# A change to a kernel

A Trainium2 kernel in raw Bass. Each change is traced through the code before it is run; then its result is given, and at the end why.

## The inputs

From the reference program:

~~~python
D_MODEL = 1024
BATCH = 1
SEQ = 256
DEPTH = 1
CHUNK = 64
Q_BLOCK = 128
MIX_WIDTH = D_MODEL
POOL_WIDTH = MIX_WIDTH // 2
POOL_WINDOWS = (2, 4, 8, 16)
POOL_GROUPS = len(POOL_WINDOWS)
POOL_GROUP_DIM = POOL_WIDTH // POOL_GROUPS
ATTN_WIDTH = MIX_WIDTH - POOL_WIDTH
DIFF_HEAD_DIM = 64
V_HEAD_DIM = 2 * DIFF_HEAD_DIM
N_DIFF_HEADS = ATTN_WIDTH // V_HEAD_DIM
IN_WIDTH = POOL_WIDTH + 3 * ATTN_WIDTH
D_FF = 2816
CONV_WIDTH = 3
ROPE_THETA = 10000.0
EPS = 1e-6
D_MIX = 2 * D_MODEL
SSD_WIDTH = D_MIX // 2
SSD_HEAD_DIM = 64
SSD_HEADS = SSD_WIDTH // SSD_HEAD_DIM
SSD_GROUPS = 2
SSD_STATE = 128
SSD_CONV = 4
SSD_XBC = SSD_WIDTH + 2 * SSD_GROUPS * SSD_STATE
ML_WIDTH = D_MIX - SSD_WIDTH
ML_HEADS = 8
ML_HEAD_DIM = ML_WIDTH // ML_HEADS
ML_CONV = 4
IN_COLS = (SSD_WIDTH + SSD_XBC + SSD_HEADS) + (4 * ML_WIDTH + 2 * ML_HEADS)
MOE_GROUPS = 4
EXPERTS_PER_GROUP = 8
N_EXPERTS = MOE_GROUPS * EXPERTS_PER_GROUP
TOP_K = 2
D_EXPERT = D_MODEL // 2
STAB_INIT = -1e30
def setup_inputs(seed=0):
    out = dict(first_inputs(seed))
    for name, value in second_inputs(seed + 1).items():
        if name != "x":
            out[name + "_2"] = value
    return out
def setup_inputs(seed=0):
    import zlib
    import numpy as np
    out = dict(_drawn_inputs(seed))
    spreads = {}
    factors = {'lambda_k2': 4.926,
     'conv_b': 2.695,
     'ml_conv_b_2': 3.43,
     'ml_i_bias_2': 64.0,
     'ml_norm_w_2': 12.517,
     'router_e_b_2': 24.151,
     'norm_f_w_2': 8.023,
     'lambda_q1': 3.803,
     'ssd_conv_b_2': 4.544,
     'ssd_norm_w_2': 4.34,
     'norm2_w_2': 3.085,
     'router_g_b_2': 5.183}
    for name, (base, spread) in spreads.items():
        noise = np.random.default_rng([zlib.crc32(name.encode()), seed]).standard_normal(out[name].shape)
        drawn = base * np.exp(spread * noise) if base else spread * noise
        out[name] = __import__('jax').numpy.asarray(drawn.astype(out[name].dtype))
    for name, factor in factors.items():
        out[name] = (out[name] * factor).astype(out[name].dtype)
    return out
~~~

## The kernel

This version passes the check below. Parts that the changes do not touch are left out, as marked.

~~~python
from contextlib import ExitStack
import numpy as np
import concourse.bass as bass
from concourse import mybir
P = 128
T = 2
S = 256
D = 1024
ALU = mybir.AluOpType
ACT = mybir.ActivationFunctionType
F32 = mybir.dt.float32
F32R = mybir.dt.float32r
I32 = mybir.dt.int32
AX = mybir.AxisListType.X
EPS = 1e-6
# ... lines 16 to 53 left out
def constants():
# ... lines 55 to 77 left out
    pool = np.zeros((P, 4, 384), np.float32)
    t = np.arange(S)
    for g, w in enumerate((2, 4, 8, 16)):
# ... lines 81 to 84 left out
    return c, pool.reshape(P, 1536)
# ... lines 86 to 89 left out
HALF_C = ((0, 128), (128, 384))
def numbered(names):
    return {n: i + 1 for i, n in enumerate(names)}
COL = numbered([(s, j) for s in ("mix", "attn", "ffn", "n1", "ssd0", "ssd1", "ml0", "ml1", "n2")
                for j in range(4 if s in ("mix", "ffn", "n1", "n2") else 2)])
# ... lines 95 to 102 stand in the diff
P_ROUTE = numbered(["counts", "gates"])
HROW = numbered(["mix", "ffn", "n1", "n2"])
TOK0 = numbered(["q", "k", "v", "p", "z0", "z1", "v0", "v1", "o0", "o1", "wm0", "wm1", "we0", "we1"])
MLS = [4, 5, 4, 5, 4, 5, 4, 4]
# ... lines 107 to 110 left out
FT0 = numbered([("up", g) for g in range(NG)] + [("xbc", c) for c in range(6)]
               + [(n, c) for c in range(4) for n in ("mq", "mk")])
CVT = numbered([("xbc", c, f) for c in range(6) for f in range(2)]
               + [(n, c, f) for c in range(4) for n in ("mq", "mk") for f in range(2)])
def piece_list():
    names = [(n, kh) for n in ("q", "k", "v", "p") for kh in range(2)]
    names += [("wo", c, kh) for kh in range(2) for c in range(2)]
# ... lines 118 to 130 left out
PI = {n: i for i, n in enumerate(PIECES)}
# ... lines 132 to 160 left out
        self.sem, self.n = sem, 0
    def up(self):
        self.n += 1
        return self.sem
def bc(ap, *shape):
    return ap.broadcast_to(list(shape))
def build(nc, a, out):
    ctx = ExitStack()
    with ctx:
        def sb(name, *shape, dt=F32):
            return ctx.enter_context(nc.sbuf_tensor(name, [P, *shape], dt))
        def sem(name):
            return ctx.enter_context(nc.semaphore("s_" + name))
        raw = [sb(f"raw{i}", PC) for i in range(RAW)]
        WH = [sb(f"WH{i}", PC, dt=F32R) for i in range(HL)]
        WL = [sb(f"WL{i}", PC, dt=F32R) for i in range(HL)]
        HTH, HTL = sb("HTH", 8, S, dt=F32R), sb("HTL", 8, S, dt=F32R)
        MXH, MXL = sb("MXH", 8, S, dt=F32R), sb("MXL", 8, S, dt=F32R)
        wsh, wsl = sb("wsh", 288, dt=F32R), sb("wsl", 288, dt=F32R)
        cn = sb("cn", NCN)
        pt = sb("pt", NPT)
        br = sb("br", NBR)
        X = sb("X", T, D)
# ... lines 184 to 190 stand in the diff
        def big(at, *shape):
            n = int(np.prod(shape))
            v = BIG[:, at:at + n]
            if len(shape) == 2:
# ... lines 195 to 201 left out
            return pt[:, PT[name] + i:PT[name] + i + n]
        def brow(name, n):
            return br[:, BR[name]:BR[name] + n]
        smat = [2]
# ... lines 206 to 212 stand in the diff
        lm = small(6)
        mx, nm, sums, rc, cc, esq = small(4), small(8), small(16), small(2), small(2), small(8)
        os_, orr = small(8), small(8)
        G = small(64).rearrange("p (t c) -> p t c", t=T)
        LE = small(64).rearrange("p (t c) -> p t c", t=T)
        DTv, AL = (small(n).rearrange("p (t c) -> p t c", t=T) for n in (32, 48))
# ... lines 219 to 225 stand in the diff
        ZZ, XBCT, XS, VV = big(0, T, D), big(2048, 12, S), big(5120, T, D), big(7168, T, D)
        pool_a = BIG[:, 9216:10752]
        pool_w = BIG[:, 10752:11264].rearrange("p (g c) -> p g c", g=4)
        ang, kk, kc = (XBCT[:, 0, 64 * i:64 * i + 64].rearrange("p (t f) -> p t f", t=T) for i in range(3))
        sin, cos = (XBCT[:, 1, 64 * i:64 * i + 64].rearrange("p (t f) -> p t f", t=T) for i in range(2))
        QKR = ZZ
        RT8 = XS.rearrange("p t (i s) -> p (t i) s", s=S)
# ... lines 233 to 239 left out
        CB = TMP[:, :, 0:384]
# ... lines 241 to 245 left out
        EE = [big(9216 + 768 + 384 * i, 384) for i in range(3)]
        OG = XBCT[:, 0:8, :].rearrange("p (t a) b -> p t (a b)", t=T)
# ... lines 248 to 250 left out
        YM = XS
# ... lines 252 to 278 left out
        YACC = [big(8 * NS + 512 * NT * i, NT, 512) for i in range(2)]
# ... lines 280 to 289 left out
        def heads4(v, t, g):
            return v[:, t, g * 512:(g + 1) * 512].rearrange("p (h c) -> p h c", h=4)
# ... lines 292 to 302 left out
        p_used, p_cols, p_tok0, p_rt, p_score, p_pmean, p_pmix, p_prob, p_av, p_ft0, p_sp, p_spT, p_cb, p_xsT, p_cum = (
            sem("p_" + n) for n in ("used", "cols", "tok0", "rt", "score", "pmean", "pmix", "prob", "av", "ft0", "sp",
                                    "spT", "cb", "xsT", "cum"))
        p_seg, p_y, p_mld, p_mls, p_mlT, p_mlv, p_route, p_gat, p_selT, p_hidT, p_back = (
# ... lines 307 to 310 left out
        a_cvi, a_cvs, a_cth, a_whs, a_sptv, a_ln, a_aexp, a_zs, a_xsc, a_sege, a_vv, a_og, a_gsq, a_emx, a_stc, a_ogt, \
            a_nexp, a_csq, a_cum = (sem("a_" + n) for n in ("cvi", "cvs", "cth", "whs", "sptv", "ln", "aexp", "zs", "xsc",
                                                     "sege", "vv", "og", "gsq", "emx", "stc", "ogt", "nexp", "csq", "cum"))
        a_route, a_xst, a_selT, a_xch, a_sg, a_hih, a_tmpc, a_yh = (
            sem("a_" + n) for n in ("route", "xst", "selT", "xch", "sg", "hih", "tmpc", "yh"))
        v_wl, v_ms, v_h0, v_coll, v_ang, v_ropm, v_rope, v_lam, v_nm, v_rec, v_sm, v_pml, v_ors, v_on, \
# ... lines 317 to 328 stand in the diff
            def load_piece(i, src):
                if i >= RAW:
                    if is_whole(i - RAW):
                        e.wait_ge(p_used, i - RAW + 1)
# ... lines 333 to 339 left out
            for t in range(T):
                e.dma_start(X[:, t, :], a["x"][t * P:(t + 1) * P, :]).then_inc(d_x[t], 16)
# ... lines 342 to 344 left out
            e.dma_start(sm[:, 0:2].bitcast(I32), a["positions"]).then_inc(d_pos, 16)
# ... lines 346 to 349 left out
            e.dma_start(gb, a["norm_final_g"].partition_broadcast(P)).then_inc(d_gb, 16)
# ... lines 351 to 353 left out
            e.wait_ge(p_cols, COL["ml1", 1])
            e.dma_start(iota, a["iota"].partition_broadcast(P)).then_inc(d_iota, 16)
            e.wait_ge(a_sq, SQ["n2", 1])
            e.dma_start(wr_raw, a["wrt"]).then_inc(d_wrt, 16)
            e.wait_ge(v_route, V_ROUTE["h2l"])
            e.dma_start(gbf, a["norm_f_w_2"].partition_broadcast(P)).then_inc(d_gbf, 16)
# ... lines 360 to 389 left out
            for t in range(T):
                e.wait_ge(v_fo, t + 1)
                e.dma_start(out[t * P:(t + 1) * P, :], X[:, t, :]).then_inc(d_out, 16)
            e.wait_ge(d_out, 16 * T)
        def scalar(e):
            own = Count(own_a)
            def split(i):
                if i >= HL:
                    e.wait_ge(p_used, i - HL + 1 if not is_whole(i - HL) else i - 2 * HL + 1)
                e.wait_ge(d_raw[i % RAW], 16 * (i // RAW + 1))
                e.activation(WH[i % HL][:, :], raw[i % RAW][:, :], ACT.Copy).then_inc(a_wh, 1)
            def squares(name, sem_x, x0):
                for t in range(T):
# ... lines 403 to 405 left out
                    e.activation(cvf, X[:, t, :], ACT.Square, accum_out=ss[:, t:t + 1]).then_inc(a_sq, 1)
            def row1(name):
                e.wait_ge(g_rstd, RSTD[name, 1])
                e.activation(H[:, 1, :], X[:, 1, :], ACT.Copy, scale=rs[:, 1:2]).then_inc(a_h1, 1)
# ... lines 410 to 416 left out
            def evac(name, t, piece):
                if t == 0:
                    e.wait_ge(p_tok0, TOK0[name])
                else:
                    e.wait_ge(p_used, piece + 1)
            e.dma_start(br[:, :], a["br"].partition_broadcast(P)).then_inc(d_br, 16)
# ... lines 423 to 498 left out
            for t in range(T):
                e.activation(sqv[t], bank[t][:, :], ACT.Square).then_inc(a_osq, 1)
# ... lines 501 to 508 left out
            for g in range(NG + 1):
                if g < NG:
                    split(PI["gate", g] + 2)
                    split(PI["val", g] + 2)
                    for f in range(2):
# ... lines 514 to 529 left out
                        e.activation(MXH[:, 2 * (g % 2) + f, :], ub[:, 1, :], ACT.Copy).then_inc(a_uph, 1)
# ... lines 531 to 537 left out
            def conv(kind, c, banks, between=None):
                cw, cb, n = (("ssd_conv_w_2", "ssd_conv_b_2", 12) if kind == "xbc"
                             else ("ml_conv_w_2", "ml_conv_b_2", 16))
                for f in range(2):
# ... lines 542 to 546 left out
                    elif kind != "xbc" and k > 14:
                        e.wait_ge(v_qk, k - 14)
# ... lines 549 to 560 left out
                    e.wait_ge(v_cvt, k)
# ... lines 562 to 565 left out
            for c in range(6):
                if c == 3:
                    e.wait_ge(d_wsm, 16)
                    e.activation(wsh[:, 0:256], ws_raw, ACT.Copy).then_inc(a_whs, 1)
                if c == 5:
                    e.wait_ge(p_sp, 1)
                    e.activation(TMP[0:32, 0, 0:256], bank[0][0:32, 0:256], ACT.Copy).then_inc(a_sptv, 1)
                conv("xbc", c, (6, 7) if c % 2 else (4, 5))
            e.wait_ge(v_lem, 1)
# ... lines 575 to 578 left out
            def z_job(c):
                for kh in range(2):
                    split(PI[f"z{c}", kh] + 2)
                for t in range(T):
                    evac(f"z{c}", t, PI[f"z{c}", 1])
                    e.activation(ZZ[:, t, c * 512:(c + 1) * 512], bank[6 + t][:, :], ACT.Silu).then_inc(a_zs, 1)
            z_job(0)
            for t in range(T):
                for b in range(2):
                    e.wait_ge(p_xsT, 2 * t + b + 1)
                    e.activation(XS[:, t, b * 512:(b + 1) * 512], bank[4 + b][:, :], ACT.Copy).then_inc(a_xsc, 1)
            e.wait_ge(p_cb, 2)
            e.wait_ge(d_cn2, 16)
            e.activation(esel, cn[0:48, CN["esel"]:CN["esel"] + 24], ACT.Copy).then_inc(a_cum, 1)
            e.activation(ident_r, ident, ACT.Copy).then_inc(a_cum, 1)
            e.activation(neg_r, const("neg", 384), ACT.Copy).then_inc(a_cum, 1)
            e.wait_ge(p_cum, P_CUM["turned"])
            e.activation(rowsT, bank[1][0:48, 0:256], ACT.Copy).then_inc(a_cum, 1)
            z_job(1)
            def gated_squares(g):
                for t in range(T):
                    k = 2 * g + t
                    e.wait_ge(v_gz, k + 1)
                    if k > 1:
                        e.wait_ge(a_gsq, k - 1)
# ... lines 604 to 629 stand in the diff
                e.wait_ge(p_mld, h + 1)
                if h == 0:
                    e.wait_ge(v_cum, V_CUM["nmx"])
                if h > 1:
                    e.wait_ge(p_mlT, h - 1)
                for t, (c0, c1) in enumerate(HALF_C):
                    e.activation(DD[h % 2][:, c0:c1], bank[4 + h % 2][:, c0:c1], ACT.Exp,
                                 bias=nmx[:, t, h:h + 1]).then_inc(a_emx, 1)
            def ml_turned(h):
                e.wait_ge(p_mlT, h + 1)
# ... lines 640 to 650 stand in the diff
            ml_exp(0)
            for h in range(8):
                if h < 7:
                    ml_exp(h + 1)
# ... lines 655 to 657 left out
                    split(PI["wm0", h - 6] + 2)
                    ml_turned(h)
                if h == 0:
                    e.activation(nmt, nmt, ACT.Exp).then_inc(a_nexp, 1)
# ... lines 662 to 673 stand in the diff
            split(PI["we", 1, 0] + 2)
            squares("n2", (v_xa, v_xa), (7, 8))
            row1("n2")
            columns("n2", "norm2_w_2", 0, (4, 5, 6, 7), HTH)
            e.wait_ge(d_wrt, 16)
            e.activation(wsh[:, 0:288], wr_raw, ACT.Copy).then_inc(a_whs, 1)
            e.wait_ge(v_h0, HROW["n2"])
            e.wait_ge(a_h1, HROW["n2"])
            e.activation(H2H, H[:, :, :], ACT.Copy).then_inc(a_route, 1)
            e.wait_ge(p_sp, 2)
            e.activation(TMP[0:36, 1, 0:256], bank[4][0:36, 0:256], ACT.Copy).then_inc(a_sptv, 1)
# ... lines 685 to 701 left out
            for j in range(3):
                n = min(4, 2 * NT - 4 * j)
                e.wait_ge(p_selT, j + 1)
                e.activation(SELT[:, 2 * j:2 * j + n // 2, :].rearrange("p a b -> p (a b)"),
                             bank[(7, 4, 5)[j]][:, 0:128 * n], ACT.Copy).then_inc(a_selT, 1)
            def turn_hidden(u):
# ... lines 708 to 710 left out
                e.activation(HIH[u % 2], bank[TBK][:, 0:256].rearrange("p (k c) -> p k c", k=2),
                             ACT.Copy).then_inc(a_hih, 1)
                e.activation(TMP[:, u % 2, 0:256], bank[TBK][:, 256:512], ACT.Copy).then_inc(a_tmpc, 1)
            def unit(u):
# ... lines 715 to 720 left out
                for i in range(2):
                    xs4 = XST[i].rearrange("p k (t c) -> p k t c", t=NT)
                    e.activation(XCH[u % 2][:, 4 * i:4 * i + 4, :].unsqueeze(2), xs4[:, :, bass.ds(tile[u], 1), :],
                                 ACT.Copy).then_inc(a_xch, 1)
# ... lines 725 to 762 left out
            for j in range(NT):
                for hf in range(2):
                    i = 2 * j + hf
                    e.activation(WH[i // 4][:, (i % 4) * 512:(i % 4 + 1) * 512], YACC[hf][:, j, :],
                                 ACT.Copy).then_inc(a_yh, 1)
            squares("out", (v_xadd, v_xadd), (10, 12))
        def vector(e):
            own = Count(own_v)
            def split(i):
                e.wait_ge(a_wh, splits_before(i) + 1)
                r, h, l = raw[i % RAW][:, :], WH[i % HL], WL[i % HL]
                e.tensor_tensor(l[:, :], r, h[:, :].bitcast(F32), ALU.subtract).then_inc(v_wl, 1)
            def mean_eps(dst, src, n):
                return e.tensor_scalar(dst, src, 1.0 / n, EPS, ALU.mult, ALU.add)
# ... lines 777 to 791 left out
            def evac(name, t, piece):
                if t == 0:
                    e.wait_ge(p_tok0, TOK0[name])
                else:
                    e.wait_ge(p_used, piece + 1)
# ... lines 797 to 912 left out
            sv = sums.rearrange("p (h c) -> p c h", c=4)[:, 0:2, :]
# ... lines 914 to 940 left out
            for g in range(NG + 1):
                if g < NG:
                    split(PI["gate", g] + 2)
                    split(PI["val", g] + 2)
                    for f in range(2):
# ... lines 946 to 962 left out
                        e.tensor_tensor(MXL[:, 2 * (g % 2) + f, :], ub[:, 1, :],
                                        MXH[:, 2 * (g % 2) + f, :].bitcast(F32), ALU.subtract).then_inc(v_mxl, 1)
# ... lines 965 to 968 left out
            for t in range(T):
                e.wait_ge(a_sq, SQ["fin", t])
                mean_eps(rs[:, t:t + 1], ss[:, t:t + 1], D).then_inc(v_ms, 1)
            e.wait_ge(d_gb, 16)
            for t in range(T):
                e.wait_ge(g_rstd, RSTD["fin", t])
# ... lines 975 to 979 left out
            def conv(kind, c, banks):
                cw, n = ("ssd_conv_w_2", 12) if kind == "xbc" else ("ml_conv_w_2", 16)
                for f in range(2):
# ... lines 983 to 987 left out
                    for tap, sh in ((2, 1), (1, 2), (0, 3)):
# ... lines 989 to 994 left out
                        else:
                            m.then_inc(v_cvt, 1)
                    if f:
                        split(PI[kind, c] + 2)
                    if kind != "xbc":
# ... lines 1000 to 1002 left out
                        e.scalar_tensor_tensor(out=dst, in0=u2, scalar=1.0, in1=u, op0=ALU.add,
                                               op1=ALU.mult).then_inc(v_qk, 1)
            for c in range(6):
                if c == 3:
                    e.wait_ge(a_whs, 1)
                    e.tensor_tensor(wsl[:, 0:256], ws_raw, wsh[:, 0:256].bitcast(F32),
                                    ALU.subtract).then_inc(v_wsl, 1)
                conv("xbc", c, (6, 7) if c % 2 else (4, 5))
            e.wait_ge(p_spT, 1)
            for t in range(T):
                e.tensor_tensor(G[:, t, :], bank[1][:, t * 64:t * 64 + 32], brow("ssd_dt_bias_2", 32),
                                ALU.add).then_inc(v_gv, 1)
            e.wait_ge(v_gv, 2)
            e.scalar_tensor_tensor(out=LE, in0=G, scalar=-1.0, in1=G, op0=ALU.mult, op1=ALU.max).then_inc(v_lem, 1)
            e.wait_ge(a_ln, 1)
            e.scalar_tensor_tensor(out=DTv, in0=G[:, :, 0:16], scalar=0.0, in1=LE[:, :, 0:16], op0=ALU.max,
                                   op1=ALU.add).then_inc(own.up(), 1)
            e.scalar_tensor_tensor(out=LF, in0=G[:, :, 24:32], scalar=0.0, in1=LE[:, :, 24:32], op0=ALU.min,
                                   op1=ALU.subtract).then_inc(v_lf, 1)
# ... lines 1022 to 1024 left out
            e.tensor_tensor(ADT, DTv, bc(AV.unsqueeze(1), P, T, 16), ALU.mult).then_inc(v_adt, 1)
            for kh in range(2):
                split(PI["z0", kh] + 2)
            for g in range(2):
                e.wait_ge(p_cb, g + 1)
                e.tensor_tensor(CB[:, g, :], bank[4 + g][:, 0:384], ux, ALU.mult).then_inc(v_cbv, 1)
# ... lines 1031 to 1033 left out
            e.tensor_scalar(csn, CS[:, :, 0:16], -1.0, None, ALU.mult).then_inc(v_cum, 1)
            e.tensor_tensor(rv, IG, CS[:, :, 16:24], ALU.subtract).then_inc(own.up(), 1)
# ... lines 1036 to 1039 left out
            e.tensor_tensor(RWr[:, :, 16:32], CS[:, :, 0:16], RW[:, :, 0:16], ALU.subtract)
            e.wait_ge(own.sem, own.n)
            e.tensor_tensor(RWr[:, :, 40:48], rv, RW[:, :, 32:40], ALU.subtract).then_inc(v_cum, 1)
            e.wait_ge(a_xsc, 4)
            for t in range(T):
                e.tensor_tensor(XDT[:, t, :].rearrange("p (h c) -> p h c", h=16),
                                XS[:, t, :].rearrange("p (h c) -> p h c", h=16),
                                bc(DTv[:, t, :].unsqueeze(2), P, 16, 64), ALU.mult).then_inc(v_xd, 1)
            split(PI["z1", 0] + 2)
            e.wait_ge(p_cum, P_CUM["turned"])
# ... lines 1050 to 1065 stand in the diff
                e.wait_ge(g_rstd, RSTD[f"ssd{g}"])
                for t in range(T):
                    yv = XS[:, t, g * 512:(g + 1) * 512]
                    e.tensor_scalar(yv, yv, grs[:, 2 * g + t:2 * g + t + 1], None, ALU.mult).then_inc(v_gn, 1)
# ... lines 1070 to 1077 stand in the diff
                        e.wait_ge(p_y, h - 2)
# ... lines 1079 to 1103 stand in the diff
                e.wait_ge(p_mls, h + 1)
                e.wait_ge(a_emx, 2 * h + 2)
                for t, (c0, c1) in enumerate(HALF_C):
                    m = e.tensor_tensor_reduce(DDi[:, c0:c1], bank[MLS[h]][:, c0:c1], DDi[:, c0:c1], KS, 0.0, ALU.mult,
                                               ALU.add, den[:, t, h:h + 1])
                    if t:
                        m.then_inc(v_sv, 1)
            def x_add(name, t, w, c, piece):
# ... lines 1112 to 1164 stand in the diff
            for h in range(8):
                ml_sums(h)
                if h < 6:
# ... lines 1168 to 1193 stand in the diff
            for c in range(2):
                for t in range(T):
                    x_add(f"we{c}", t, 4 + 2 * c + t, c, PI["we", c, 1])
            row0("n2")
            columns("n2", "norm2_w_2", 0, (4, 5, 6, 7), HTH, HTL)
            e.wait_ge(a_whs, 2)
            e.tensor_tensor(wsl[:, 0:288], wr_raw, wsh[:, 0:288].bitcast(F32), ALU.subtract).then_inc(v_wsl, 1)
            e.wait_ge(a_route, A_ROUTE["h2h"])
            e.tensor_tensor(H2L, H[:, :, :], H2H.bitcast(F32), ALU.subtract).then_inc(v_route, 1)
            e.wait_ge(p_spT, 2)
            e.wait_ge(v_route, V_ROUTE["h2l"])
            for t in range(T):
                e.tensor_tensor(L[:, t, :], bank[5][:, t * 64:t * 64 + 36], brow("router_g_b_2", 36),
                                ALU.add).then_inc(own.up(), 1)
            def bt(v, n):
                return bc(v.unsqueeze(2), P, T, n)
            def after():
                e.wait_ge(own.sem, own.n)
            def top1(vals, n, iot, mval, onehot):
                eq, idx = (topq, topi) if n == 32 else (topq[:, :, 0:n], topi)
                after()
                e.reduce_max(mval, vals, AX).then_inc(own.up(), 1)
# ... lines 1216 to 1218 left out
                e.scalar_tensor_tensor(out=eq, in0=eq, scalar=-100.0, in1=bc(iot.unsqueeze(1), P, T, n),
                                       op0=ALU.mult, op1=ALU.add).then_inc(own.up(), 1)
                after()
                e.tensor_reduce(idx[:, :, 0], eq, AX, ALU.min).then_inc(own.up(), 1)
# ... lines 1223 to 1225 left out
            e.tensor_tensor(ge2, L[:, :, 0:4], bt(gmx, 4), ALU.subtract).then_inc(v_route, 1)
            after()
            e.tensor_scalar(goh, goh, 1.0, 1e30, ALU.subtract, ALU.mult).then_inc(own.up(), 1)
            after()
            for t in range(T):
                e.tensor_tensor(el[:, t, :].rearrange("p (g c) -> p g c", g=4),
                                L[:, t, 4:36].rearrange("p (g c) -> p g c", g=4),
                                bc(goh[:, t, :].unsqueeze(2), P, 4, 8), ALU.add).then_inc(own.up(), 1)
            top1(el, 32, const("iota", 32, 4), m1_, oh1)
            after()
            e.scalar_tensor_tensor(out=el, in0=oh1, scalar=-2e30, in1=el, op0=ALU.mult,
                                   op1=ALU.add).then_inc(own.up(), 1)
            top1(el, 32, const("iota", 32, 4), m2_, oh2)
            after()
            e.tensor_tensor(MM, oh1, oh2, ALU.add).then_inc(v_route, 1)
# ... lines 1241 to 1243 left out
            e.tensor_tensor_scan(inc, ones[:, 0:32], cnt, 0.0, ALU.mult, ALU.add).then_inc(own.up(), 1)
            after()
            e.tensor_tensor(off, inc, cnt, ALU.subtract).then_inc(own.up(), 1)
            e.tensor_scalar(fits, cnt, 128.0, None, ALU.is_le).then_inc(own.up(), 1)
            e.memset(pad, 0.0).then_inc(own.up(), 1)
            for b in range(1, NT):
# ... lines 1250 to 1260 left out
                e.reduce_sum(pad[:, 0:1], t1, AX).then_inc(own.up(), 1)
# ... lines 1262 to 1267 left out
                e.tensor_tensor(pad[:, 2:3], pad[:, 2:3], pad[:, 0:1], ALU.add).then_inc(own.up(), 1)
# ... lines 1269 to 1271 left out
                e.tensor_tensor(OI, OI, bc(t1.unsqueeze(1), P, 2, 32), ALU.subtract).then_inc(own.up(), 1)
# ... lines 1273 to 1287 left out
            e.tensor_tensor_scan(US, bc(ones[:, 0:1], P, 32 * NT), FLf, 0.0, ALU.mult, ALU.add).then_inc(own.up(), 1)
# ... lines 1289 to 1291 left out
            for i, code in enumerate(("ecode", "tcode")):
# ... lines 1293 to 1295 left out
                e.reduce_sum(TB[:, i:i + 1], FLf, AX).then_inc(own.up(), 1)
# ... lines 1297 to 1360 left out
            def gather_y(u):
                for hf in range(2):
                    yv = YACC[hf][:, bass.ds(tile[u], 1), :]
                    if u:
                        e.wait_ge(v_yg, 2 * u - 1 + hf)
                    e.tensor_tensor(yv, bank[YB[hf]][:, :].unsqueeze(1), yv, ALU.add).then_inc(v_yg, 1)
            def turn_hidden(u):
# ... lines 1368 to 1370 left out
                e.tensor_tensor(HIL[u % 2], bank[TBK][:, 0:256].rearrange("p (k c) -> p k c", k=2),
                                HIH[u % 2].bitcast(F32), ALU.subtract).then_inc(v_hil, 1)
# ... lines 1373 to 1428 left out
            e.wait_ge(g_yz, 2)
# ... lines 1430 to 1434 left out
            for j in range(NT):
                for hf in range(2):
# ... lines 1437 to 1439 left out
                    e.tensor_tensor(l, YACC[hf][:, j, :], h.bitcast(F32), ALU.subtract).then_inc(v_yl, 1)
            e.wait_ge(p_back, 1)
            add_to_x((0, 1, 2, 3))
            for t in range(T):
                e.wait_ge(a_sq, SQ["out", t])
                mean_eps(rs[:, t:t + 1], ss[:, t:t + 1], D).then_inc(v_ms, 1)
            e.wait_ge(d_gbf, 16)
            for t in range(T):
                e.wait_ge(g_rstd, RSTD["out", t])
                e.scalar_tensor_tensor(out=X[:, t, :], in0=X[:, t, :], scalar=rs[:, t:t + 1], in1=gbf, op0=ALU.mult,
                                       op1=ALU.mult).then_inc(v_fo, 1)
        def gpsimd(e):
            def power(v, k):
                e.wait_ge(v_ms, k)
                e.tensor_tensor(v, v, const("mh", v.shape[1]), ALU.pow).then_inc(g_rstd, 1)
            def row_powers(name):
                for t in range(T):
                    power(rs[:, t:t + 1], RSTD[name, t])
            e.wait_ge(d_cn, 16)
            row_powers("mix")
            for t in range(T):
                power(orr[:, 4 * t:4 * t + 4], RSTD["attn", t])
            row_powers("ffn")
            row_powers("fin")
            row_powers("n1")
            e.wait_ge(v_xd, 2)
# ... lines 1466 to 1477 stand in the diff
                e.memset(v, 0.0).then_inc(g_yz, 1)
            row_powers("out")
        def tensor(e):
            def three(out_, ah, al, bh, bl, start, stop):
# ... lines 1482 to 1484 left out
            def warm(n, w):
                for _ in range(n):
# ... lines 1487 to 1510 left out
            def tok_half(lh, ll, i, kh, banks, free=(), tok0=False, cols=None, ready=None, between=None):
                wh, wl = piece(i, 4)
                for t in range(T):
                    if free:
                        e.wait_ge(free[t][0], free[t][1])
                    for k in range(4):
                        if t == 0:
                            col_ready(cols, 4 * kh + k)
                        if ready and t == 0:
                            e.wait_ge(*ready[k])
                        ts = slice(t * 128, (t + 1) * 128)
                        p = three(bank[banks[t]][:, :], lh[:, 4 * kh + k, ts], ll[:, 4 * kh + k, ts], wh[:, k, :],
                                  wl[:, k, :], kh == 0 and k == 0, kh == 1 and k == 3)
                    if t:
                        p.then_inc(p_used, 1)
                    elif tok0:
                        p.then_inc(p_tok0, 1)
                    if t == 0 and between:
                        between()
# ... lines 1530 to 1632 left out
            e.wait_ge(v_coll, COL["attn", 1])
# ... lines 1634 to 1659 left out
            def small_proj(n, k):
                h, l = (v[:, 0:8 * n].rearrange("p (k n) -> p k n", k=8) for v in (wsh, wsl))
                e.wait_ge(v_wsl, k)
# ... lines 1663 to 1689 left out
            e.wait_ge(v_lf, 1)
            e.wait_ge(v_adt, 1)
# ... lines 1692 to 1695 left out
            def turn_rows():
                e.wait_ge(v_cum, V_CUM["rows"])
# ... lines 1698 to 1702 left out
            def turn_max():
                e.wait_ge(v_cum, V_CUM["max"])
# ... lines 1705 to 1707 left out
            for t in range(T):
                for b in range(2):
                    if t:
                        e.wait_ge(a_xsc, b + 1)
                    else:
                        e.wait_ge(v_cbv, b + 1)
# ... lines 1714 to 1718 left out
            tok_half(HTH, HTL, PI["z1", 1], 1, (6, 7), tok0=True, between=turn_max)
# ... lines 1720 to 1722 left out
            def ssd_seg(h):
                if h < 2:
                    e.wait_ge(a_xsc, 3 + h)
                else:
                    e.wait_ge(v_mn, h - 1)
                e.matmul(bank[4 + h % 2][:, 0:256], row_of(h), rowsT, start=True, stop=True).then_inc(p_seg, 1)
            def ssd_y(h):
                hb, hc, ee = h // 8, (h % 8) * 64, EE[h % 3]
                xd0, xd1 = XDT[:, 0, h * 64:(h + 1) * 64], XDT[:, 1, h * 64:(h + 1) * 64]
                e.wait_ge(v_ww, h + 1)
                e.matmul(bank[hb][:, hc:hc + 64], ee[:, 0:128], xd0, start=True, stop=True)
                e.matmul(bank[2 + hb][:, hc:hc + 64], ee[:, 128:256], xd0, start=True, stop=False)
                e.matmul(bank[2 + hb][:, hc:hc + 64], ee[:, 256:384], xd1, start=False, stop=True).then_inc(p_y, 1)
# ... lines 1736 to 1751 stand in the diff
                    e.wait_ge(v_mn, 15 + h)
                else:
                    e.wait_ge(v_sv, h - 1)
                e.matmul(b[:, 0:384], ident_r, neg_r, start=True, stop=False)
                e.matmul(b[:, 0:128], row_of(16 + h), rowsT[:, 0:128], start=False, stop=False)
                e.matmul(b[:, 128:384], row_of(16 + h), rowsT, start=False, stop=True).then_inc(p_mld, 1)
            def ml_s(h):
# ... lines 1759 to 1762 left out
                elif h == 7:
                    e.wait_ge(v_sv, 7)
                else:
                    e.wait_ge(a_stc, h)
                e.wait_ge(v_qk, 4 * (h // 2) + 4)
                e.matmul(b[:, 0:128], q[:, 0:128], k[:, 0:128], start=True, stop=True)
                e.matmul(b[:, 128:384], q[:, 128:256], k, start=True, stop=True).then_inc(p_mls, 1)
            def ml_y(h):
# ... lines 1771 to 1774 left out
                e.wait_ge(v_sv, h + 1)
                for j in range(3):
                    m = e.transpose(bank[MLY[h]][:, j * 128:(j + 1) * 128], DD[h % 2][:, j * 128:(j + 1) * 128],
                                    ident)
                m.then_inc(p_mlT, 1)
            def ml_v(h):
# ... lines 1781 to 1786 stand in the diff
            def conv(kind, c, free, between=None):
                feature_tiles(PI[kind, c], (6, 7), 0, free, True, between)
            def cvt_free(kind, c):
                k = CVT[kind, c, 0]
                return (v_cvt, k - 2), (v_cvt, k - 1)
            conv("mq", 0, ((a_og, 3), (a_og, 4)))
            columns(XS[:, :, 512:1024], (0, 2), ((v_gn, 3), (v_gn, 4)),
                    ((v_coll, COL["ssd0", 0]), (v_coll, COL["ssd0", 1])))
# ... lines 1795 to 1802 left out
            e.wait_ge(v_coll, COL["ssd1", 1])
            for h in range(8):
# ... lines 1805 to 1807 left out
                else:
                    k = CVT["mk", 3, 0]
                    tok_half(MXH, MXL, PI["wm0", h - 6], h - 6, (6, 7), () if h > 6 else ((v_cvt, k), (v_cvt, k + 1)),
                             tok0=h > 6, between=lambda: next_head(h))
# ... lines 1812 to 1816 left out
            e.wait_ge(v_coll, COL["ml0", 1])
# ... lines 1818 to 1820 left out
            e.wait_ge(v_coll, COL["ml1", 1])
# ... lines 1822 to 1976 left out
~~~

## The check

Each version is built for the chip and then run in the instruction-level simulator with its race detector on. The run must end, and the outputs must be finite and agree with the reference within bounds. A version can fail by a data race, a semaphore race, a deadlock, NaN or inf, wrong values, a read of memory that it has not written, or a refusal by the build. The simulator fills memory that was never written with NaN and refuses most reads of bytes that still belong to an earlier tile.

## Change 1, to the kernel above

~~~diff
--- before.py
+++ after.py
@@ -95,8 +95,8 @@
 P_CUM = numbered(["sums", "turned", "max"])
 V_CUM = numbered(["bias", "rows", "max", "nmx"])
 A_CUM = numbered(["sel", "ident", "neg", "rows"])
-RSTD = numbered([(s, t) for s in ("mix", "attn", "ffn", "fin", "n1") for t in range(T)] + ["ssd0", "ssd1"]
-                + [(s, t) for s in ("ml0", "ml1", "n2", "out") for t in range(T)])
+RSTD = numbered([(s, t) for s in ("mix", "attn", "ffn", "fin", "n1") for t in range(T)]
+                + ["ssd0", "ssd1", "ml0", "ml1"] + [(s, t) for s in ("n2", "out") for t in range(T)])
 SQ = numbered([(s, t) for s in ("mix", "ffn", "fin", "n1", "n2", "out") for t in range(T)])
 V_ROUTE = numbered(["h2l", "ge2", "mm", "units", "dm", "gates"])
 A_ROUTE = numbered(["h2h", "ge2", "dm"])
@@ -184,7 +184,7 @@
         H = sb("H", T, D)
         TMP = sb("TMP", 2, 512)
         CV = sb("CV", 4, S)
-        sm = sb("sm", 400)
+        sm = sb("sm", 416)
         RND = sb("RND", 792, dt=F32R)
         BIG = sb("BIG", 11264)
         bank = [ctx.enter_context(nc.psum_tensor(f"bank{i}", [P, 512], F32)) for i in range(8)]
@@ -206,7 +206,7 @@
         def small(n):
             v = sm[:, smat[0]:smat[0] + n]
             smat[0] += n
-            assert smat[0] <= 400
+            assert smat[0] <= 416
             return v
         ss, rs = small(2), small(2)
         posf = small(2)
@@ -219,7 +219,7 @@
         AV, ADT, LF = small(16), AL[:, :, 0:16], AL[:, :, 16:24]
         gss, grs = small(4), small(4)
         nmt, nmx, den = (small(16).rearrange("p (t h) -> p t h", t=T) for _ in range(3))
-        mu, va = (small(16).rearrange("p (b h) -> p b h", b=4) for _ in range(2))
+        vmean, dsq, va = (small(16).rearrange("p (g t h) -> p g t h", g=2, t=T) for _ in range(3))
         TBI = small(4).bitcast(I32)
         gs = [small(1) for _ in range(2)]
         IG = G[:, :, 16:24]
@@ -317,12 +317,12 @@
             v_xadd, v_upg, v_upt, v_upm, v_mxl, v_fx = (
                 sem("v_" + n) for n in ("wl", "ms", "h0", "coll", "ang", "ropm", "rope", "lam", "nm", "rec",
                                         "sm", "pml", "ors", "on", "xadd", "upg", "upt", "upm", "mxl", "fx"))
-        v_cvt, v_qk, v_wsl, v_gv, v_lem, v_lf, v_adt, v_cbv, v_xd, v_ww, v_gz, v_gn, v_cum, v_mn, v_sv, v_ymd, v_cen, \
+        v_cvt, v_qk, v_wsl, v_gv, v_lem, v_lf, v_adt, v_cbv, v_xd, v_ww, v_gz, v_gn, v_cum, v_mn, v_sv, \
             v_gh, v_xa = (sem("v_" + n) for n in ("cvt", "qk", "wsl", "gv", "lem", "lf", "adt", "cbv", "xd", "ww",
-                                                  "gz", "gn", "cum", "mn", "sv", "ymd", "cen", "gh", "xa"))
+                                                  "gz", "gn", "cum", "mn", "sv", "gh", "xa"))
         v_route, v_sel, v_xst, v_gm, v_xc, v_gs, v_hid, v_hil, v_yg, v_yl, v_fo = (
             sem("v_" + n) for n in ("route", "sel", "xst", "gm", "xc", "gs", "hid", "hil", "yg", "yl", "fo"))
-        g_rstd, g_xsd, g_yz = (sem("g_" + n) for n in ("rstd", "xsd", "yz"))
+        g_rstd, g_xsd, g_vm, g_vc, g_yz = (sem("g_" + n) for n in ("rstd", "xsd", "vm", "vc", "yz"))
         own_v, own_a = (sem("own_" + n) for n in "va")
         s_join = sem("join")
         def sync(e):
@@ -604,26 +604,25 @@
                     e.activation(cvf[:, t * 512:(t + 1) * 512], XS[:, t, g * 512:(g + 1) * 512], ACT.Square,
                                  accum_out=gss[:, k:k + 1]).then_inc(a_gsq, 1)
             fill = [(n, kh) for n in ("v0", "v1", "o0", "o1") for kh in range(2)]
-            for h in range(17):
-                if h < 16:
+            for pair, (n, kh) in enumerate(fill):
+                for h in (2 * pair, 2 * pair + 1):
                     e.wait_ge(v_mn, h + 1)
                     e.activation(EE[h % 3], EE[h % 3], ACT.Exp).then_inc(a_sege, 1)
-                if h % 2 == 0 and h < 16:
-                    n, kh = fill[h // 2]
-                    split(PI[n, kh] + 2)
-                    if kh:
-                        c = int(n[1])
-                        for t in range(T):
-                            evac(n, t, PI[n, 1])
-                            if n[0] == "v":
-                                e.activation(VV[:, t, c * 512:(c + 1) * 512], bank[6 + t][:, :],
-                                             ACT.Copy).then_inc(a_vv, 1)
-                            else:
-                                e.activation(OG[:, t, c * 512:(c + 1) * 512], bank[6 + t][:, :],
-                                             ACT.Copy).then_inc(a_og, 1)
-                if h == 9:
+                split(PI[n, kh] + 2)
+                c = int(n[1])
+                for t in range(T if kh else 0):
+                    evac(n, t, PI[n, 1])
+                    if n[0] == "v":
+                        for i in range(4):
+                            m = e.activation(VV[:, t, (4 * c + i) * 128:(4 * c + i + 1) * 128],
+                                             bank[6 + t][:, i * 128:(i + 1) * 128], ACT.Copy,
+                                             accum_out=vmean[:, c, t, i:i + 1])
+                        m.then_inc(a_vv, 1)
+                    else:
+                        e.activation(OG[:, t, c * 512:(c + 1) * 512], bank[6 + t][:, :], ACT.Copy).then_inc(a_og, 1)
+                if pair == 5:
                     gated_squares(0)
-                elif h == 13:
+                elif pair == 7:
                     columns("ssd0", "ssd_norm_w_2", 0, (0, 2), MXH[:, 0:4, :])
             gated_squares(1)
             def ml_exp(h):
@@ -640,11 +639,10 @@
                 if h > 1:
                     e.wait_ge(p_mlv, h - 1)
                 e.activation(ST[h % 2], bank[MLY[h]][:, 0:384], ACT.Copy).then_inc(a_stc, 1)
-            def centre_squares(g):
+            def value_squares(g):
+                e.wait_ge(p_mlv, 4 * g + 4)
                 for t in range(T):
-                    e.wait_ge(v_cen, 2 * g + t + 1)
-                    e.activation(TMP[:, t, :].rearrange("p (h c) -> p h c", h=4), heads4(YM, t, g),
-                                 ACT.Square).then_inc(a_csq, 1)
+                    e.activation(TMP[:, t, :], bank[2 * t + g][:, :], ACT.Square).then_inc(a_csq, 1)
             conv("mq", 0, (6, 7))
             columns("ssd1", "ssd_norm_w_2", 4, (0, 2), MXH[:, 4:8, :])
             conv("mk", 0, (6, 7))
@@ -662,12 +660,12 @@
                 elif h == 3:
                     e.wait_ge(a_og, 4)
                     e.activation(OG, OG, ACT.Tanh, scale=0.5).then_inc(a_ogt, 1)
-                elif h == 5:
-                    centre_squares(0)
+                elif h == 4:
+                    value_squares(0)
                 elif h == 6:
                     columns("ml0", "ml_norm_w_2", 0, (0, 2), HTH[:, 0:4, :])
+            value_squares(1)
             split(PI["wm1", 0] + 2)
-            centre_squares(1)
             split(PI["wm1", 1] + 2)
             split(PI["we", 0, 0] + 2)
             columns("ml1", "ml_norm_w_2", 4, (0, 2), HTH[:, 4:8, :])
@@ -1050,16 +1048,15 @@
             e.tensor_tensor_scan(cmax, bc(ones[0:8, 0:1], 8, 256), bank[2][0:8, 0:256], -3.0e38, ALU.mult,
                                  ALU.max).then_inc(v_cum, 1)
             split(PI["z1", 1] + 2)
-            def gated(g):
+            def gated(g, t):
                 e.wait_ge(p_y, 8 * g + 8)
                 if g == 0:
                     e.wait_ge(g_xsd, 2)
                     e.wait_ge(a_zs, 4)
-                for t in range(T):
-                    yv, zv = XS[:, t, g * 512:(g + 1) * 512], ZZ[:, t, g * 512:(g + 1) * 512]
-                    e.tensor_tensor(yv, bank[2 * t + g][:, :], yv, ALU.add).then_inc(own.up(), 1)
-                    e.wait_ge(own.sem, own.n)
-                    e.tensor_tensor(yv, yv, zv, ALU.mult).then_inc(v_gz, 1)
+                yv, zv = XS[:, t, g * 512:(g + 1) * 512], ZZ[:, t, g * 512:(g + 1) * 512]
+                e.tensor_tensor(yv, bank[2 * t + g][:, :], yv, ALU.add).then_inc(own.up(), 1)
+                e.wait_ge(own.sem, own.n)
+                e.tensor_tensor(yv, yv, zv, ALU.mult).then_inc(v_gz, 1)
             def group_norm(g):
                 e.wait_ge(a_gsq, 2 * g + 2)
                 mean_eps(grs[:, 2 * g:2 * g + 2], gss[:, 2 * g:2 * g + 2], 512).then_inc(v_ms, 1)
@@ -1070,8 +1067,8 @@
             fill = [(n, kh) for n in ("v0", "v1", "o0", "o1") for kh in range(2)]
             e.wait_ge(v_cbv, 2)
             e.wait_ge(v_cum, V_CUM["bias"])
-            for h in range(17):
-                if h < 16:
+            for pair in range(8):
+                for h in (2 * pair, 2 * pair + 1):
                     ee, b = EE[h % 3], bank[4 + h % 2]
                     e.wait_ge(p_seg, h + 1)
                     if h > 2:
@@ -1079,25 +1076,25 @@
                     e.tensor_scalar(ee[:, 0:256], b[:, 0:256], csn[:, 0, h:h + 1], 0.0, ALU.add, ALU.min)
                     e.tensor_scalar(ee[:, 256:384], b[:, 128:256], csn[:, 1, h:h + 1], 0.0, ALU.add,
                                     ALU.min).then_inc(v_mn, 1)
-                if h:
-                    ee = EE[(h - 1) % 3]
-                    e.wait_ge(a_sege, h)
-                    e.tensor_tensor(ee, ee, CB[:, (h - 1) // 8, :], ALU.mult).then_inc(v_ww, 1)
-                if h % 2 == 0 and h < 16:
-                    split(PI[fill[h // 2]] + 2)
-                if h == 2:
+                split(PI[fill[pair]] + 2)
+                for h in (2 * pair, 2 * pair + 1):
+                    ee = EE[h % 3]
+                    e.wait_ge(a_sege, h + 1)
+                    e.tensor_tensor(ee, ee, CB[:, h // 8, :], ALU.mult).then_inc(v_ww, 1)
+                if pair == 1:
                     e.wait_ge(p_cum, P_CUM["max"])
                     e.tensor_scalar(nmx, bank[3][:, 0:16].rearrange("p (t c) -> p t c", t=T), -1.0, None,
                                     ALU.mult).then_inc(own.up(), 1)
                     e.wait_ge(own.sem, own.n)
                     e.tensor_tensor(nmt, nmx, CS[:, :, 16:24], ALU.subtract).then_inc(v_cum, 1)
-                if h == 9:
-                    gated(0)
-                elif h == 11:
+                if pair in (4, 5):
+                    gated(0, pair - 4)
+                elif pair == 6:
                     group_norm(0)
-                elif h == 13:
+                elif pair == 7:
                     columns("ssd0", "ssd_norm_w_2", 0, (0, 2), MXH[:, 0:4, :], MXL[:, 0:4, :])
-            gated(1)
+            for t in range(T):
+                gated(1, t)
             group_norm(1)
             def ml_sums(h):
                 DDi = DD[h % 2]
@@ -1112,53 +1109,34 @@
                 xv = X[:, t, c * 512:(c + 1) * 512]
                 evac(name, t, piece)
                 e.tensor_tensor(xv, bank[w][:, :], xv, ALU.add).then_inc(v_xa, 1)
-            def divide(g):
-                d4, n4 = den[:, :, 4 * g:4 * g + 4], nmt[:, :, 4 * g:4 * g + 4]
+            def head_scales(g):
+                d4 = den[:, :, 4 * g:4 * g + 4]
                 e.wait_ge(v_sv, 4 * g + 4)
                 e.scalar_tensor_tensor(out=d4, in0=d4, scalar=-1.0, in1=d4, op0=ALU.mult,
                                        op1=ALU.max).then_inc(own.up(), 1)
                 e.wait_ge(own.sem, own.n)
                 e.wait_ge(a_nexp, 1)
-                e.tensor_tensor(d4, d4, n4, ALU.max).then_inc(own.up(), 1)
+                e.tensor_tensor(d4, d4, nmt[:, :, 4 * g:4 * g + 4], ALU.max).then_inc(own.up(), 1)
                 e.wait_ge(own.sem, own.n)
-                e.reciprocal(d4, d4).then_inc(own.up(), 1)
+                e.tensor_tensor(dsq[:, g], d4, d4, ALU.mult).then_inc(own.up(), 1)
                 e.wait_ge(own.sem, own.n)
+                e.tensor_scalar(dsq[:, g], dsq[:, g], 4 * EPS, 1e-37, ALU.mult, ALU.max).then_inc(own.up(), 1)
                 e.wait_ge(p_mlv, 4 * g + 4)
+                e.wait_ge(a_ogt, 1)
                 for t in range(T):
-                    e.tensor_tensor(heads4(YM, t, g), bank[2 * t + g][:, :].rearrange("p (h c) -> p h c", h=4),
-                                    bc(d4[:, t, :].unsqueeze(2), P, 4, 128), ALU.mult).then_inc(v_ymd, 1)
-                for t in range(T):
-                    e.wait_ge(v_ymd, 2 * g + t + 1)
-                    e.reduce_sum(mu[:, 2 * t + g, :], heads4(YM, t, g), AX).then_inc(own.up(), 1)
-                for t in range(T):
-                    b = 2 * t + g
-                    e.wait_ge(own.sem, own.n - 1)
-                    e.tensor_scalar(mu[:, b, :], mu[:, b, :], 1.0 / 128, None, ALU.mult).then_inc(own.up(), 1)
-            def centre(g, after):
+                    e.scalar_tensor_tensor(out=YM[:, t, g * 512:(g + 1) * 512], in0=OG[:, t, g * 512:(g + 1) * 512],
+                                           scalar=1.0, in1=bank[2 * t + g][:, :], op0=ALU.add,
+                                           op1=ALU.mult).then_inc(own.up(), 1)
+                e.wait_ge(a_csq, 2 * g + 2)
+                e.reduce_sum(va[:, g], TMP[:, :, :].rearrange("p t (h c) -> p t h c", h=4), AX).then_inc(own.up(), 1)
+                e.wait_ge(own.sem, own.n)
+                e.scalar_tensor_tensor(out=va[:, g], in0=va[:, g], scalar=4.0 / 128, in1=dsq[:, g], op0=ALU.mult,
+                                       op1=ALU.add).then_inc(v_ms, 1)
+            def scale_heads(g):
+                e.wait_ge(g_rstd, RSTD[f"ml{g}"])
                 for t in range(T):
                     yv = heads4(YM, t, g)
-                    if t == 0:
-                        e.wait_ge(own.sem, after)
-                    e.tensor_tensor(yv, yv, bc(mu[:, 2 * t + g, :].unsqueeze(2), P, 4, 128),
-                                    ALU.subtract).then_inc(v_cen, 1)
-                for t in range(T):
-                    b = 2 * t + g
-                    e.wait_ge(a_csq, 2 * g + t + 1)
-                    e.reduce_sum(va[:, b, :], TMP[:, t, :].rearrange("p (h c) -> p h c", h=4),
-                                 AX).then_inc(own.up(), 1)
-                    e.wait_ge(own.sem, own.n)
-                    mean_eps(va[:, b, :], va[:, b, :], 128).then_inc(v_ms, 1)
-            def gate_heads(g):
-                for t in range(T):
-                    yv, ov = heads4(YM, t, g), heads4(OG, t, g)
-                    e.wait_ge(g_rstd, RSTD[f"ml{g}", t])
-                    e.tensor_tensor(yv, yv, ov, ALU.mult).then_inc(own.up(), 1)
-                for t in range(T):
-                    yv = heads4(YM, t, g)
-                    e.wait_ge(own.sem, own.n - 1 + t)
-                    e.scalar_tensor_tensor(out=yv, in0=yv, scalar=0.5,
-                                           in1=bc(va[:, 2 * t + g, :].unsqueeze(2), P, 4, 128), op0=ALU.mult,
-                                           op1=ALU.mult).then_inc(v_gh, 1)
+                    e.tensor_tensor(yv, yv, bc(va[:, g, t, :].unsqueeze(2), P, 4, 128), ALU.mult).then_inc(v_gh, 1)
             conv("mq", 0, (6, 7))
             columns("ssd1", "ssd_norm_w_2", 4, (0, 2), MXH[:, 4:8, :], MXL[:, 4:8, :])
             conv("mk", 0, (6, 7))
@@ -1168,26 +1146,20 @@
                     conv("mk" if h % 2 else "mq", h // 2 + 1, (6, 7))
                 else:
                     split(PI["wm0", h - 6] + 2)
-                if h == 3:
-                    e.wait_ge(a_ogt, 1)
-                    e.tensor_scalar(OG, OG, 1.0, None, ALU.add).then_inc(own.up(), 1)
-                elif h == 4:
-                    divide(0)
-                    mu_done = own.n
+                if h == 4:
+                    head_scales(0)
                 elif h == 5:
-                    centre(0, mu_done)
+                    scale_heads(0)
                 elif h == 6:
-                    gate_heads(0)
                     columns("ml0", "ml_norm_w_2", 0, (0, 2), HTH[:, 0:4, :], HTL[:, 0:4, :])
             for t in range(T):
                 x_add("wm0", t, 6 + t, 0, PI["wm0", 1])
             split(PI["wm1", 0] + 2)
-            divide(1)
-            centre(1, own.n)
+            head_scales(1)
             split(PI["wm1", 1] + 2)
+            scale_heads(1)
             for t in range(T):
                 x_add("wm1", t, 6 + t, 1, PI["wm1", 1])
-            gate_heads(1)
             split(PI["we", 0, 0] + 2)
             columns("ml1", "ml_norm_w_2", 4, (0, 2), HTH[:, 4:8, :], HTL[:, 4:8, :])
             split(PI["we", 1, 0] + 2)
@@ -1466,12 +1438,17 @@
             for t in range(T):
                 xs = XS[:, t, :].rearrange("p (h c) -> p h c", h=16)
                 e.tensor_tensor(xs, xs, bc(brow("ssd_d_2", 16).unsqueeze(2), P, 16, 64), ALU.mult).then_inc(g_xsd, 1)
+            for c in range(2):
+                e.wait_ge(a_vv, 2 * c + 2)
+                e.tensor_scalar(vmean[:, c], vmean[:, c], -1.0 / 128, None, ALU.mult).then_inc(g_vm, 1)
+                e.wait_ge(g_vm, c + 1)
+                for t in range(T):
+                    vv = heads4(VV, t, c)
+                    e.tensor_tensor(vv, vv, bc(vmean[:, c, t, :].unsqueeze(2), P, 4, 128), ALU.add).then_inc(g_vc, 1)
             power(grs[:, 0:2], RSTD["ssd0"])
             power(grs[:, 2:4], RSTD["ssd1"])
-            for t in range(T):
-                power(va[:, 2 * t, :], RSTD["ml0", t])
-            for t in range(T):
-                power(va[:, 2 * t + 1, :], RSTD["ml1", t])
+            for g in range(2):
+                power(va[:, g].rearrange("p t h -> p (t h)"), RSTD[f"ml{g}"])
             row_powers("n2")
             e.wait_ge(p_cols, COL["ml1", 1])
             for v in YACC:
@@ -1736,16 +1713,14 @@
             fill = [(n, kh) for n in ("v0", "v1", "o0", "o1") for kh in range(2)]
             fill_free = {"v0": ((a_zs, 3), (a_zs, 4)), "v1": ((a_vv, 1), (a_vv, 2)), "o0": ((a_vv, 3), (a_vv, 4)),
                          "o1": ((a_og, 1), (a_og, 2))}
-            for h in range(17):
-                if h < 16:
-                    ssd_seg(h)
-                if h % 2 == 0 and h < 16:
-                    n, kh = fill[h // 2]
-                    tok_half(HTH, HTL, PI[n, kh], kh, (6, 7), () if kh else fill_free[n], tok0=kh)
-                if h:
-                    ssd_y(h - 1)
-                if h == 13:
+            for pair, (n, kh) in enumerate(fill):
+                ssd_seg(2 * pair)
+                ssd_seg(2 * pair + 1)
+                tok_half(HTH, HTL, PI[n, kh], kh, (6, 7), () if kh else fill_free[n], tok0=kh)
+                if pair == 7:
                     columns(XS[:, :, 0:512], (0, 2), ((v_gn, 1), (v_gn, 2)))
+                ssd_y(2 * pair)
+                ssd_y(2 * pair + 1)
             def ml_d(h):
                 b = bank[4 + h % 2]
                 if h < 2:
@@ -1781,6 +1756,7 @@
                 s_, hb, hc = ST[h % 2], h // 4, (h % 4) * 128
                 v0, v1 = VV[:, 0, h * 128:(h + 1) * 128], VV[:, 1, h * 128:(h + 1) * 128]
                 e.wait_ge(a_stc, h + 1)
+                e.wait_ge(g_vc, 2 * hb + 2)
                 e.matmul(bank[hb][:, hc:hc + 128], s_[:, 0:128], v0, start=True, stop=True)
                 e.matmul(bank[2 + hb][:, hc:hc + 128], s_[:, 128:256], v0, start=True, stop=False)
                 e.matmul(bank[2 + hb][:, hc:hc + 128], s_[:, 256:384], v1, start=False, stop=True).then_inc(p_mlv, 1)
~~~

### Trace

1. Hunks in order.
 - RSTD: ml0 and ml1 become one entry each.
 - `sm` goes from 400 to 416 columns; `vmean`, `dsq`, `va` (16 each) replace `mu`, `va`.
 - Semaphores `v_ymd` and `v_cen` go; `g_vm` and `g_vc` come.
 - Scalar: the SSD loop runs by pairs, `v` is evacuated in 128-column parts with `accum_out`, and `value_squares` reads banks 2t+g into TMP.
 - Vector: the pair loop, `gated(g, t)`, and `head_scales` and `scale_heads` in place of divide, centre and gate.
 - Pool: centring of VV, and powers over 8 columns.
 - Tensor: the pair loop, and `ml_v` waits on `g_vc`.

2. Space and numbering. The views grow from 32 to 48 columns and the limit grows by 16, which is 64 bytes a partition. RSTD now gives n1 9 and 10, ssd0 11, ssd1 12, ml0 13, ml1 14, n2 15 and 16, out 17 and 18. `head_scales` raises `v_ms` once per g, after the one increment from each `group_norm`, so the counts agree. `power(va[:, g]...)` needs 8 columns of `const("mh", 8)`; the widest use printed before is 4. The layout of `mh` is in left-out lines, so this stays open without a guess.

3. Is the algebra equal? With n the centred numerator and d the denominator, the old result is (n/d)·rsqrt(mean(n²)/d² + eps)·0.5·(1+tanh). The new `va` is 4·mean(n²) + 4·eps·d², whose power -0.5 is half of rsqrt(mean(n²) + eps·d²). Multiplying by n(1+tanh) gives the same value. Subtracting each row's mean of `v` before a linear combination centres the combination. The square d·d could overflow for a very large exp(-m); the printed lines do not give the bias range.

4. Who writes `vmean` before Pool reads it? For c=0, each t has four activations writing `vmean[:, 0, t, i:i+1]`, and the last raises `a_vv`; the Trainium skill calls ScalarE's queue strict FIFO. Counts reach 2 after v0 and 4 after v1. Pool waits for 2 then 4, scales, waits `g_vm` 1 then 2, and adds into VV, raising `g_vc` to 2 then 4. `ml_v(0)` waits for 2 and `ml_v(4)` waits for 4. These are SBUF operands only, so Pool is allowed them. That chain closes.

5. Does the pair loop deadlock? Pair 0: PE issues seg 0 and 1, the token half, then y(0), which waits `v_ww` 1. Vector makes `v_mn` 1 and 2, then splits after Scalar, whose exps need only `v_mn` 2; then come `v_ww` 1 and 2. Pair 1: vector's h=3 waits `p_y` 1, which y(0) gave; seg(2) waits `v_mn` 1. Pair 7: h=15 waits `p_y` 13, which is y(12) of pair 6; PE does its columns before y(14), and they wait `v_gn` 2 from pair 6. The EE slots for h=14 and 15 are 2 and 0, and slot 0's last user is h=12. No cycle appears.

6. `gated(0, 0)` runs in pair 4 after `p_y` 8, and y(7) is in pair 3. `gated(0, 1)` runs in pair 5, Scalar's squares run in pair 5, and `group_norm(0)` follows in pair 6 with `a_gsq` 2. Pool's new waits need only `a_vv` 4 from pair 3, so `g_rstd` 11 is reachable. Bank 3's `nmx` read in pair 1 precedes y(8), which waits `v_ww` 9. Closed.

7. Removed waits: `v_ymd` and `v_cen` ordered YM producers with Scalar. Scalar now reads PSUM instead, so who else reads those banks? For g=0, Scalar at h=4 does `e.wait_ge(p_mlv, 4 * g + 4)` and then `ACT.Square` from `bank[2 * t + g]`: banks 0 and 2, all 128 partitions.

8. Vector at h=4, in `head_scales(0)`, waits `v_sv` 4, own, `a_nexp` 1, `p_mlv` 4 and `a_ogt` 1. It then runs `scalar_tensor_tensor` with `in1=bank[2 * t + g][:, :]`: banks 0 and 2 again. `e.wait_ge(a_csq, 2 * g + 2)` stands only after both of these reads. Is there another order? `a_nexp` comes from Scalar's h=0 and `a_ogt` from h=3, both before the squares. `v_sv` is Vector's own. `p_mlv` 4 releases both engines alike. Scalar's squares wait on nothing that Vector does after its bank reads. No printed line orders the two.

9. Is a pair of reads harmless? The Trainium skill's PSUM page says that two engines on one bank and quadrant at once raise `PSUM_COLLISION`, with ScalarE read against VectorE read included, and that readers mostly get wrong data. Elsewhere in the printed code such pairs are ordered: `ml_sums` waits `a_emx` 2h+2 before Vector reads the bank that Scalar's exp read. The old `divide` was the only reader of the value banks.

10. The second group: Scalar issues `value_squares(1)` before `split(PI["wm1", 0] + 2)`, and Vector's matching split waits on that split's `a_wh` before `head_scales(1)`. So banks 1 and 3 are read by Scalar first, and that pair is ordered. At h=4 Vector has no such split between the squares and `head_scales(0)`; the conv's split sits ahead of both.

11. TMP reuse: Vector's `va[:, 0]` reduction comes before `ml_sums(7)`, whose `v_sv` leads to `p_mlv` 8, for which `value_squares(1)` waits. `ml_v(7)` uses pieces already split, so the moved wait makes no visible cycle. Whether Scalar's conv at h=5 writes TMP is in left-out lines.

12. Weighing. The pair loop, the Pool centring and the algebra hold. The width of `mh` is undecided. What the printed lines show is an unordered Scalar and Vector access to banks 0 and 2 in the first head group, on every run. The forecast is a PSUM bank conflict; the remaining doubt is whether a conflict between two reads is counted.

Verdict before the run: it fails with a data race (chance of passing: 36 in 100).

### Result

The version failed with a data race.

~~~text
PsumBankConflict: PSUM bank conflict (core 0): DVE READ(bank0) and the earlier Activation READ(bank0) both use PSUM bank 0, partitions 0-31, and nothing orders them: the earlier instruction is Activation instruction #382 and engine DVE is only synchronized with Activation instructions through #381.
Prior Instruction I-2382 : ACT Activation wait:S[s_p_mlv]>=4 out=[dt.float32@TMP_set:[[1024, 128], [1, 512]]] in=[dt.float32@bank0_set:[[512, 128], [1, 512]], 0, 1, 0] func=ActivationFunctionType.Square  update:S[s_a_csq]++1
Current Instruction I-5588 : DVE TensorScalarPtr wait:S[s_a_ogt]>=1 out=[dt.float32@BIG_set+5120:[[11264, 128], [1, 512]]] in=[dt.float32@BIG_set+2048:[[11264, 128], [1, 512]], 1, dt.float32@bank0_set:[[512, 128], [1, 512]]] op0=AluOpType.add reverse0=False op1=AluOpType.mult reverse1=False apply_transpose=False is_tensor_scalar_addr=False is_scalar_tensor_tensor=True is_tensor_tensor_scan=False negate_second_output=False  update:S[s_own_v]++1
~~~

## Trying a fix

Step 8 found it: Activation #382, the `Square` on bank0 behind `p_mlv` 4, and the DVE read behind `a_ogt` 1 have no order, since `a_csq` 2 is awaited only afterwards. The repair moves that wait before both bank reads; it covers banks 0 and 2, and states the order for banks 1 and 3.

~~~diff
--- before.py
+++ after.py
@@ -1124,9 +1124,9 @@
                 e.wait_ge(p_mlv, 4 * g + 4)
                 e.wait_ge(a_ogt, 1)
+                e.wait_ge(a_csq, 2 * g + 2)
                 for t in range(T):
                     e.scalar_tensor_tensor(out=YM[:, t, g * 512:(g + 1) * 512], in0=OG[:, t, g * 512:(g + 1) * 512],
                                            scalar=1.0, in1=bank[2 * t + g][:, :], op0=ALU.add,
                                            op1=ALU.mult).then_inc(own.up(), 1)
-                e.wait_ge(a_csq, 2 * g + 2)
                 e.reduce_sum(va[:, g], TMP[:, :, :].rearrange("p t (h c) -> p t h c", h=4), AX).then_inc(own.up(), 1)
                 e.wait_ge(own.sem, own.n)
~~~

Two increments of `a_csq` per group mean that both squares have finished before Vector touches either bank. Scalar's squares need only `p_mlv`, and Vector raises nothing for another engine between the old and the new place of the wait, so no new cycle arises. The risks left are faults the conflict hid: the width of `mh`, the place of `ml_v(7)` in left-out lines, and values at large exp(-m). They weigh less than the clear cure. Chance of passing: 83 in 100.

The patched version passed the check.

The run confirms the moved wait; the patched version was not run on a chip. It cures the fault with slightly more order than needed: `bank[0]`'s read now also waits for the square on `bank[2]`, an overlap a wait of `2 * g + t + 1` inside the loop would keep. Nothing else of the change is lost. The second group was already ordered by the split.

## Why change 1 failed

The rule is the PSUM page's of the Trainium skill, and the simulator enforces it: two engines may not use one bank and quadrant at once, two reads included, so something must order the two accesses.

Before the change, Vector's `divide` alone read what `ml_v` wrote in banks 0 to 3. Scalar squared the centred values in `YM`, in SBUF, after `v_cen`, so no such order was needed. A chip would be harmed whenever the two reads overlap in time (not run).

The trace in hindsight. The forecast was right. Step 8 decided it.

Step 7 is partly false in "`v_ymd` and `v_cen` ordered YM producers with Scalar": only `v_cen` was waited on by Scalar, while `v_ymd` was waited on inside Vector's own `divide`. Step 9's "reads the bank that Scalar's exp read" fits h=0 to 6; at h=7 the exp reads bank 5 and `MLS[7]` is 4. Step 11's "`ml_v(7)` uses pieces already split" does not fit the printed `ml_v`, which reads `ST` and `VV` and no weight piece.

Steps 2, 3 and 11 left doubts that the printed lines could not settle. The patched version keeps the 8-column `mh` power, the squared `den` and the TMP use, and it passed, so in the simulator these hold for the inputs run. The message settles step 12's doubt: two reads count.

To carry over. When a change lets a second engine read a PSUM bank that one engine used to evacuate, check that something orders the two engines' reads wherever they share a quadrant. A wait before the later read does it, directly or through a chain such as the split of the second group; a wait that stands only before the use of the other engine's result comes too late.
